# A change to a kernel

A Trainium2 kernel in raw Bass. Each change is traced through the code before it is run; then its result is given, and at the end why.

## The inputs

From the reference program:

~~~python
D_MODEL = 1024
BATCH = 1
SEQ = 512
DEPTH = 2
N_A_LAYERS = DEPTH // 2
N_B_LAYERS = DEPTH - N_A_LAYERS
EPS = 1e-6
CHUNK = 128
A_WIDTH = 2 * D_MODEL
A_GROUP_WIDTH = 256
A_GROUPS = A_WIDTH // A_GROUP_WIDTH
HEAD_DIM = 128
DILATED_GROUPS = ((128, 1), (512, 4), (2048, 16))
N_GROUPS = len(DILATED_GROUPS)
Q_HEADS_PER_GROUP = D_MODEL // HEAD_DIM
KV_HEADS_PER_GROUP = 2
Q_PER_KV = Q_HEADS_PER_GROUP // KV_HEADS_PER_GROUP
N_Q_HEADS = N_GROUPS * Q_HEADS_PER_GROUP
N_KV_HEADS = N_GROUPS * KV_HEADS_PER_GROUP
B_WIDTH = Q_HEADS_PER_GROUP * HEAD_DIM
BAND = 128
DEPTH_2 = 1
CHUNK_2 = 64
LEFT_CHUNKS = 8
BAND_2 = (LEFT_CHUNKS + 1) * CHUNK_2
N_HEADS = 8
HEAD_DIM_2 = 64
D_ATTN = N_HEADS * HEAD_DIM_2
REL_CLIP = 128
D_CONV = 512
CONV_WIDTH = 31
N_BRANCH = 2
D_IN = 3 * D_ATTN + 2 * D_CONV + N_BRANCH * D_MODEL
D_FF = 2816
_drawn_inputs = setup_inputs
def setup_inputs(seed=0):
    out = dict(first_inputs(seed))
    for name, value in second_inputs(seed + 1).items():
        if name != "x":
            out[name + "_2"] = value
    return out
def setup_inputs(seed=0):
    import zlib
    import numpy as np
    out = dict(_drawn_inputs(seed))
    spreads = {}
    factors = {'a_ada_b': 7.431,
     'a_norm_g': 3.946,
     'a_sgu_g': 8.0,
     'a_b_spatial': 8.0,
     'kv_ada_b': 8.0,
     'kv_norm_g': 8.0,
     'k_norm_g': 8.0,
     'b_ada_b': 8.0,
     'b_norm_g': 8.0,
     'b_q_norm_g': 8.0,
     'conv_glu_bias_2': 200.0,
     'conv_ln_b_2': 200.0,
     'ffn2_norm_post_2': 29.016,
     'ffn1_norm_pre_2': 8.0,
     'ffn1_w_gate_2': 3.333,
     'ffn1_w_up_2': 3.123,
     'ffn1_w_down_2': 3.135,
     'ffn1_norm_post_2': 8.0,
     'mix_norm_pre_2': 8.0,
     'gate_bias_2': 8.0,
     'rel_table_2': 8.0,
     'w_attn_out_2': 3.715,
     'conv_dw_b_2': 64.0,
     'conv_ln_g_2': 64.0,
     'mix_norm_post_2': 29.482,
     'ffn2_norm_pre_2': 8.0}
    for name, (base, spread) in spreads.items():
        noise = np.random.default_rng([zlib.crc32(name.encode()), seed]).standard_normal(out[name].shape)
        drawn = base * np.exp(spread * noise) if base else spread * noise
        out[name] = __import__('jax').numpy.asarray(drawn.astype(out[name].dtype))
    for name, factor in factors.items():
        out[name] = (out[name] * factor).astype(out[name].dtype)
    return out
~~~

## The kernel

This version passes the check below. Parts that the changes do not touch are left out, as marked.

~~~python
from contextlib import ExitStack
import numpy as np
import concourse.bass as bass
from concourse import mybir
ALU = mybir.AluOpType
ACT = mybir.ActivationFunctionType
AX = mybir.AxisListType.X
F32 = mybir.dt.float32
F32R = mybir.dt.float32r
P = 128
D = 1024
KD = D // P
T = 512
TT = T // P
EPS = 1e-6
# ... lines 16 to 19 left out
NKV = 2
# ... lines 21 to 50 left out
    done = [sum(m == n for m, _ in order) for n in range(CT)]
# ... lines 52 to 76 left out
        self.eng, self.sem, self.base, self.n, self.i, self.per = eng, sem, 0, 0, None, 0
    def done(self, ins):
        ins.then_inc(self.sem, 1)
        self.n += 1
        at = self.base + self.n
        self.eng.wait_ge(self.sem, at if self.i is None else self.i * self.per + at)
# ... lines 83 to 88 left out
QUAD = P // 4
# ... lines 90 to 112 left out
def build(nc, x, c, a_ada_w, a_ada_b, a_norm_g, a_w_in, a_sgu_g, a_w_spatial, a_b_spatial, a_w_out,
# ... lines 114 to 128 left out
    with ctx:
        KB = 1024
        BASE = 16512
        W0, X0, HH, HL, BH, BL, U = (BASE + k * KB for k in (0, 48, 64, 80, 96, 128, 160))
        END = 229360
        SMALL = END - 3584 - (END - 3584) % 32
        TMP = SMALL - 16 * KB
        TILE = 4 * T
        def at(name, offset, cols, dt=F32, rows=P):
            return nc.alloc_sbuf_tensor_at("s_" + name, [rows, cols], dt, offset=offset)
# ... lines 139 to 144 left out
        b_high = at("b_high", BH, 16 * T, F32R)
        b_low = at("b_low", BL, 16 * T, F32R)
        ident = at("ident", SMALL, P)
        ones = at("ones", SMALL + 512, P)
# ... lines 149 to 152 left out
        tiny = at("tiny", SMALL + 3168, 96)
        acc_sq = at("acc_sq", TMP, T)
        x_sq_out = [at(f"x_sq_out{j}", o, D) for j, o in enumerate((TMP + 2 * TILE, HH))]
        diag = at("diag", TMP + TILE, T)
        rstd = at("rstd", TMP + TILE, T)
        sq = [at(f"sq{j}", TMP + (2 + j) * TILE, T) for j in range(2)]
        n1 = [at(f"n1{j}", TMP + (4 + j) * TILE, T) for j in range(2)]
        xin = at("xin", BH, TT * D)
        ada_w = [at(f"ada_w{j}", BH + 16 * KB + 4 * KB * j, D) for j in range(4)]
        ada0_w = [at(f"ada0_w{j}", o, 2 * D) for j, o in enumerate(
            (BH + 16 * KB, BH + 24 * KB, BL + 16 * KB, BL + 24 * KB, U + 8 * KB))]
        ada0_acc = at("ada0_acc", U + 16 * KB, 2 * D)
        gate_acc = at("gate_acc", U + 8 * KB, D)
        rows = [at(f"rows{j}", TMP + 512 * j, P) for j in range(3)]
        ada_t = [at(f"ada_t{j}", o, KD * QUAD) for j, o in enumerate((TMP + 14 * KB, TMP))]
        c_row = at("c_row", HL, P, rows=KD)
        wsp = at("wsp", U + 24 * KB, AG * P)
        relrow = at("relrow", TMP + 6 * TILE, 3 * P, rows=H2)
# ... lines 171 to 173 left out
        ug = [at(f"ug{j}", U + 8 * KB + j * TILE, T) for j in range(2)]
        zs = [at(f"zs{j}", U + 12 * KB + j * TILE, T) for j in range(2)]
        y32 = [at(f"y32{j}", U + 16 * KB + j * TILE, T) for j in range(2)]
        vs = [at(f"vs{j}", U + 20 * KB + j * TILE, T) for j in range(2)]
        ws = [at(f"ws{j}", U + 24 * KB + j * TILE, T) for j in range(2)]
        ada2_w = [at(f"ada2_w{j}", TMP + 8 * KB + 4 * KB * j, D) for j in range(2)]
        ada2_acc = at("ada2_acc", TMP + 4 * KB, D)
# ... lines 181 to 190 stand in the diff
        yf = [at(f"yf{j}", TMP + (5 + j) * TILE, T) for j in range(2)]
        qT = [[at(f"qT{j}{g}", BH + 16 * KB + (3 * j + g) * TILE, T) for g in range(GROUPS)] for j in range(2)]
        s_row = [at(f"s_row{j}", BH + 28 * KB + j * TILE, T) for j in range(2)]
        pT0 = [at(f"pT0{j}", BL + j * 4 * KB, 4 * 256) for j in range(2)]
        pT12 = [at(f"pT12{j}", BL + 24 * KB + j * 4 * KB, 2 * T) for j in range(2)]
        dist = at("dist", U + 24 * KB, T)
        bias = at("bias", U + 26 * KB, T)
        q_squares = at("q_squares", TMP, GROUPS * T)
        q_sq = [q_squares[:, g * T:(g + 1) * T] for g in range(GROUPS)]
        q_sums = at("q_sums", TMP + 14 * KB, GROUPS * TT * QUAD)
        zb = [at(f"zb{j}", TMP + (3 + j) * TILE, T) for j in range(2)]
        hid_high = [at(f"hid_high{k}", BH + k * TILE if k < 16 else U + (k - 16) * TILE, T, F32R) for k in range(FFK)]
        hid_low = [at(f"hid_low{k}", BL + k * TILE if k < 16 else U + (k - 10) * TILE, T, F32R) for k in range(FFK)]
        sg = [at(f"sg{j}", TMP + 8 * KB + j * TILE, T) for j in range(2)]
        hd = [at(f"hd{j}", TMP + 12 * KB + j * TILE, T) for j in range(2)]
        x_tok = [at(f"x_tok{t}", X0 + t * 4 * KB, D) for t in range(TT)]
        x_keep = at("x_keep", U + 24 * KB, D)
        gain_post = at("gain_post", U + 24 * KB, D)
        gain_pre = at("gain_pre", TMP + 4 * KB, D)
        f_tok = [at(f"f_tok{j}", BH + j * 4 * KB, D) for j in range(2)]
        h_tok = [at(f"h_tok{j}", BH + (8 + j * 4) * KB, D) for j in range(2)]
# ... lines 212 to 233 left out
        acc = [bank("acc0"), bank("acc1")]
        misc = bank("misc")
        sc = [bank("sc0"), bank("sc1"), bank("sc2")]
        tr = [bank("tr"), misc]
# ... lines 238 to 245 left out
        def sem(name):
            return ctx.enter_context(nc.semaphore(name))
# ... lines 248 to 250 left out
        evac = [sem("evac0"), sem("evac1")]
# ... lines 252 to 254 left out
        x_sq, x_rcp, diag_ready, spread_ready = (
            sem(n) for n in ("x_sq", "x_rcp", "diag_ready", "spread_ready"))
# ... lines 257 to 272 left out
        sq_ready, sq_added = sem("sq_ready"), sem("sq_added")
        stat_ready, ms_ready, root_ready = sem("stat_ready"), sem("ms_ready"), sem("root_ready")
        h32_ready, h_high_ready, h_ready = sem("h32_ready"), sem("h_high_ready"), sem("h_ready")
        rows_used = sem("rows_used")
        x2_turned, x_kept, x_tok_set = sem("x2_turned"), sem("x_kept"), sem("x_tok_set")
        gains_landed, eps_ready = sem("gains_landed"), sem("eps_ready")
        f_sq, f_sum, f_root, f_scaled = sem("f_sq"), sem("f_sum"), sem("f_root"), sem("f_scaled")
        x_tok_ready, xt_sq, xt_root = sem("x_tok_ready"), sem("xt_sq"), sem("xt_root")
        h_tok_ready, h_turned = sem("h_tok_ready"), sem("h_turned")
        v_sq, v_ms, v_root = sem("v_sq"), sem("v_ms"), sem("v_root")
# ... lines 283 to 288 stand in the diff
        scores_ready, scores_taken, top_ready = sem("scores_ready"), sem("scores_taken"), sem("top_ready")
        near_taken = sem("near_taken")
        p_ready, p_scaled, p_turned = sem("p_ready"), sem("p_scaled"), sem("p_turned")
        p_stored = [sem("p_stored0"), sem("p_stored1")]
        pv_ready, o_taken = sem("pv_ready"), sem("o_taken")
        qsq_summed, qms_ready, q_root = sem("qsq_summed"), sem("qms_ready"), sem("q_root")
# ... lines 295 to 307 left out
            sem(n) for n in ("p2_turned", "p2_stored", "pv2_ready", "o2_high", "o2_ready"))
        m32_ready, m_high, m_ready = sem("m32_ready"), sem("m_high"), sem("m_ready")
        dist_int, dist_thinned = sem("dist_int"), sem("dist_thinned")
        out_stored = sem("out_stored")
        A_A, A_KV, A_B, SC_K, HGB, HLB = 0, 8, 16, 24, 41, 57
        V_SS, V_MS, V_RT, V_R, V_PART = 0, 4, 8, 12, 24
# ... lines 314 to 319 stand in the diff
                return cols[:, COL[name] + n:COL[name] + n + 1]
            return cols[:, bass.ds(n + COL[name], 1)]
        def kview(w):
            return w.rearrange("(k p) n -> p k n", p=P)
        W = {"a_in": kview(a_w_in[0]), "a_out": kview(a_w_out[0]), "kv": kview(w_kv), "b_in": kview(b_w_in[0]),
             "b_out": kview(b_w_out[0]), "in2": kview(w_in_2[0]), "attn": kview(w_attn_out_2[0]),
# ... lines 326 to 332 left out
        def quarter(t, j):
            return t.rearrange("p (n j i) -> p j n i", j=4, i=QUAD)[:, j]
        def quarter_sums(pe, out, squares, start=True, stop=True):
            for j in range(4):
                rows_j = out[j * QUAD:(j + 1) * QUAD, :].rearrange("p (n i) -> p n i", i=QUAD)
                mm = pe.matmul(rows_j, ones[:, 0:QUAD], quarter(squares, j), start=start, stop=stop, skip_group_check=True)
            return mm
        def first_of(t):
            return t.rearrange("p (n i) -> p n i", i=QUAD)[:, :, 0]
# ... lines 342 to 347 left out
        def _(sp):
# ... lines 349 to 388 left out
            def gains(post, pre=None):
                for dst, src in ((gain_post, post), (gain_pre, pre)):
                    if src is not None:
                        sp.dma_start(dst[:, :], src[0][None, :].broadcast_to([P, D])).then_inc(gains_landed, 16)
# ... lines 393 to 398 left out
            for t in range(TT):
                sp.dma_start(xin[:, t * D:(t + 1) * D], x[0, t * P:(t + 1) * P, :]).then_inc(x_landed, 16)
# ... lines 401 to 406 left out
            sp.dma_start(bsb[:, :].rearrange("p (g t) -> p g t", g=AG),
                         a_b_spatial[0][None, :, :].broadcast_to([P, AG, P])).then_inc(bsb_landed, 16)
# ... lines 409 to 482 left out
        def _(pool):
            own = Chain(pool, pool_own)
            own.done(pool.memset(ident[:, :], 0.0))
            pool.memset(ones[:, :], 1.0).then_inc(consts_ready, 1)
# ... lines 487 to 491 left out
            for k in range(KD):
                if k >= 5:
                    pool.wait_ge(ada0_used, k - 4)
                pool.dma_start(ada0_w[k % 5][:, :], aw[:, k, 0:2 * D]).then_inc(ada0_landed[k % 5], 16)
# ... lines 496 to 500 left out
            for k in range(KD):
                if k >= 4:
                    pool.wait_ge(ada_used, k - 3)
                pool.dma_start(ada_w[k % 4][:, :], aw[:, k, 2 * D:3 * D]).then_inc(ada_landed[k % 4], 16)
# ... lines 505 to 510 left out
            for w, blocks, b0 in ((kv_ada_w, 2, 3), (b_ada_w[0], 3, 5)):
                wv = w.rearrange("(k p) n -> p k n", p=P)
                with pool.Fori(0, blocks) as i:
                    for k in range(KD):
                        pool.wait_ge(ada_used, (i + (b0 - 2)) * KD + (k - 1))
                        pool.dma_start(ada2_w[k % 2][:, :], wv[:, k, bass.ds(i * D, D)]).then_inc(ada2_landed[k % 2], 16)
# ... lines 517 to 538 left out
            def tile_sum():
                pool.wait_ge(conv_step, CONV * CT)
                cy_n = [cy[:, n * T:(n + 1) * T] for n in range(CT)]
                for j in range(2):
                    pool.tensor_tensor(ln[j][:, :], cy_n[2 * j], cy_n[2 * j + 1], ALU.add).then_inc(cy_added, 1)
                pool.wait_ge(cy_added, 2)
                pool.tensor_tensor(ln[0][:, :], ln[0][:, :], ln[1][:, :], ALU.add).then_inc(cy_added, 1)
            tile_sum()
        @block.tensor
        def _(pe):
# ... lines 549 to 568 left out
            def sum_square(n, k):
                pe.wait_ge(sq_ready, KD * (n - 1) + k + 1)
                pe.matmul(misc[:, :], ones[:, :], sq[k % 2][:, :], start=(k == 0), stop=(k == KD - 1))\
                  .then_inc(sq_added, 1)
            def sums(n):
                if n > 0:
                    pe.wait_ge(ms_ready, n)
                if n in PE_NORMS:
                    for k in range(KD):
                        sum_square(n, k)
                else:
                    pe.wait_ge(sq_added, KD * n)
                    pe.matmul(misc[:, :], ones[:, :], acc_sq[:, :], start=True, stop=True).then_inc(stat_ready, 1)
            def ada_sum(table, b, off=0, bank=ob):
# ... lines 583 to 585 left out
                quarter_sums(pe, bank[:, at_:at_ + KD * QUAD], table[:, off:off + D]).then_inc(ada_read, 1)
            pe.wait_ge(consts_ready, 2)
            pe.wait_ge(c_landed, 16)
            pe.transpose(sc[0][:, 0:KD], c_row[:, :], ident[0:KD, 0:KD]).then_inc(c_turned, 1)
# ... lines 590 to 603 left out
            pe.wait_ge(diag_ready, 1)
            pe.matmul(misc[:, :], ones[:, :], diag[:, :], start=True, stop=True).then_inc(spread_ready, 1)
# ... lines 606 to 655 left out
            for n in range(AN):
# ... lines 657 to 664 left out
                for t in range(TT):
                    mm = pe.matmul(sc[1 + j][:, t * P:(t + 1) * P], v_tok[:, n * T + t * P:n * T + (t + 1) * P],
# ... lines 667 to 670 left out
                    pe.wait_ge(ada_used, (n // 4 + 2) * KD)
                    ada_sum(ada2_acc, n // 4 + 3)
            q0, t0 = C0["ao"], T0["ao"] // 2
            for s in range(2):
                chunk(q0 + s)
                product(s, t0, s, tall, 0, b_high, b_low, 0, AN, *((y_ready, 0) if s == 0 else ()))
            with pe.Fori(1, 4) as i:
# ... lines 678 to 696 stand in the diff
                        pe.wait_ge(evac[j], T0["kv"] // 2 + m + 1)
                        if n >= 2:
                            pe.wait_ge(v1_stored, n - 1)
                        for t in range(TT):
                            v_t = v_raw[j][:, t * P:(t + 1) * P] if n < NKV else \
# ... lines 702 to 707 stand in the diff
                        *((h_ready, KD) if m == 0 else ()))
# ... lines 709 to 714 stand in the diff
                b = t % 2
                if b == h == 0:
                    chunk(C0["qz"] + t // 2)
                if h == 0:
                    pe.wait_ge(evac[b], TQ + t // 2)
                for k in range(4 * h, 4 * h + 4):
# ... lines 721 to 724 left out
                    pe.matmul(acc[b][:, :], w_high[:, o:o + P], hi, start=(k == 0), stop=False, skip_group_check=True)
                    pe.matmul(acc[b][:, :], w_high[:, o:o + P], lo, start=False, stop=False, skip_group_check=True)
                    mm = pe.matmul(acc[b][:, :], w_low[:, o:o + P], hi, start=False, stop=(k == KD - 1),
# ... lines 728 to 765 left out
            def square_sums(s):
# ... lines 767 to 770 left out
                quarter_sums(pe, ob[:, 0:GROUPS * TT * QUAD], q_squares[:, :]).then_inc(qsq_summed, 1)
# ... lines 772 to 794 left out
            pe.wait_ge(k_done, KVH)
# ... lines 796 to 940 left out
            def ffn(l):
# ... lines 942 to 960 left out
                if l == 1:
                    gate_up(1, 3)
                    pe.wait_ge(ms_ready, 3)
# ... lines 964 to 1042 left out
            def conv_mean():
                pe.wait_ge(cy_added, 3)
                pe.matmul(sc[2][:, :], ones[:, :], ln[0][:, :], start=True, stop=True).then_inc(ln_sum, 1)
            def conv_squares(n):
# ... lines 1047 to 1049 left out
                quarter_sums(pe, sc[2][:, 0:P], ln[n % 2][:, :], n == 0, n == CT - 1).then_inc(ln_sq_summed, 1)
            for n in range(H2 * TT):
# ... lines 1052 to 1069 left out
                if n == LN_AT + 6:
                    pe.wait_ge(ln_diag, 1)
                    pe.matmul(sc[2][:, :], ones[:, :], ln[2][:, :], start=True, stop=True).then_inc(ln_spread, 1)
# ... lines 1073 to 1097 left out
        def _(act):
            def high_part(q, s, tiles, used=None):
# ... lines 1100 to 1105 left out
                act.activation(w_high[:, part], raw[:, part], ACT.Copy).then_inc(w_high_ready, 1)
# ... lines 1107 to 1111 left out
            def root(n):
                act.wait_ge(ms_ready, n + 1)
                act.activation(n1[1][:, :], n1[0][:, :], ACT.Sqrt).then_inc(root_ready, 1)
            def square(src, j, n, m):
                if not isinstance(m, int) or KD * (n - 1) + m >= 2:
                    act.wait_ge(sq_added, m + (KD * (n - 1) - 1))
                act.activation(sq[j][:, :], src, ACT.Square).then_inc(sq_ready, 1)
            def high_of(src, dst, k, ready, at_least, done, shift=None):
                act.wait_ge(ready, at_least)
                if shift is None:
                    act.activation(seg(dst, k * T, T), src, ACT.Copy).then_inc(done, 1)
                else:
                    act.activation(seg(dst, k * T, T), src, ACT.Identity, bias=shift).then_inc(done, 1)
            for table, names in ((0, ROWS_A), (1, ROWS_B)):
# ... lines 1126 to 1133 left out
                if table == 0:
                    act.wait_ge(c_turned, 1)
                    act.activation(tiny[:, 64:72], sc[0][:, 0:KD], ACT.Silu).then_inc(c_ready, 1)
# ... lines 1137 to 1139 left out
            for k in range(KD):
                act.wait_ge(x_turned, k + 1)
                act.activation(xT[:, k * T:(k + 1) * T], xb[k % 3][:, :], ACT.Copy).then_inc(x_stored, 1)
# ... lines 1143 to 1148 left out
            act.wait_ge(ms_ready, 1)
            act.activation(tiny[:, V_RT:V_RT + 4], tiny[:, V_MS:V_MS + 4], ACT.Sqrt).then_inc(root_ready, 1)
# ... lines 1151 to 1159 left out
            for b in range(4):
                act.wait_ge(half_used, b + 1)
                high_part(b + 1, 0, 0)
                if b == 1:
                    act.wait_ge(wsp_turned, 1)
                    act.activation(wsT[:, 0:512], sc[0][:, :], ACT.Copy)
                    act.activation(wsT[:, 512:1024], tr[0][:, :], ACT.Copy).then_inc(wsT_ready, 1)
# ... lines 1167 to 1173 left out
                for t in range(TT):
# ... lines 1175 to 1178 left out
                    act.activation(sq[t % 2][:, :].rearrange("p (n e) -> p n e", e=P), v_bt, ACT.Square,
                                   accum_out=tiny[:, V_PART + 4 * t + b:V_PART + 4 * t + b + 1]).then_inc(v_sq, 1)
            act.wait_ge(v_ms, 1)
            act.activation(tiny[:, V_RT:V_RT + 4], tiny[:, V_MS:V_MS + 4], ACT.Sqrt).then_inc(v_root, 1)
            q0, t0 = C0["uz"] // 2, T0["uz"]
            with act.Fori(0, 8) as i:
                for j in range(2):
                    next_high(i + q0, j, 4 * i + (t0 + 2 * j))
                    act.wait_ge(tile_ready, 4 * i + (t0 + 2 * j + 1))
                    act.activation(ug[j][:, :], acc[0][:, :], ACT.Gelu_apprx_tanh).then_inc(evac[0], 1)
                    act.wait_ge(tile_ready, 4 * i + (t0 + 2 * j + 2))
                    act.activation(zs[j][:, :], acc[1][:, :], ACT.Silu).then_inc(evac[1], 1)
                    high_of(y32[j][:, :], b_high, 2 * i + j, y32_ready, 2 * i + (j + 1), y_high_ready)
            q0, t0 = C0["ao"] // 2, T0["ao"]
            for i in range(4):
                for s in range(2):
# ... lines 1195 to 1218 stand in the diff
                            act.wait_ge(v1_turned, n - 1)
                        act.activation(v_raw[t][:, :], acc[t][:, :], ACT.Copy).then_inc(evac[t], 1)
                if m < 4:
                    for k in (2 * m, 2 * m + 1):
                        high_of(n1[k % 2][:, :], h_high, k, h32_ready, 2 * KD + k + 1, h_high_ready,
                                shift=ada[:, SHIFT_B + k:SHIFT_B + k + 1])
# ... lines 1225 to 1232 left out
            def store_g0(a, r):
# ... lines 1234 to 1239 left out
                act.activation(pT0[a % 2][:, o:o + n * P], tr[0][:, 0:n * P], ACT.Copy).then_inc(p_stored[0], 1)
# ... lines 1241 to 1251 left out
            def leave(t):
# ... lines 1253 to 1258 left out
                if n < 3:
# ... lines 1260 to 1267 left out
                    act.activation(q_sq[n][:, :].rearrange(order[1], **size), q_n, ACT.Square).then_inc(evac[b], 1)
                else:
                    if s > 1:
                        act.wait_ge(o_taken, s - 1)
                    act.activation(zb[j][:, :], acc[b][:, :], ACT.Silu).then_inc(evac[b], 1)
# ... lines 1273 to 1284 left out
            for s in range(NQ):
                for n in range(4):
                    t = slot_tile(s, n)
                    if n == 3:
                        act.wait_ge(qms_ready, s + 1)
                        act.activation(tiny[:, Q_RT:Q_RT + 12], tiny[:, Q_MS:Q_MS + 12], ACT.Sqrt).then_inc(q_root, 1)
# ... lines 1291 to 1351 left out
            def row_root(name, t):
                act.wait_ge(f_sum, TOK0[name] + t + 1)
                half = name != "wo"
                act.activation(tiny[:, F_RT + t:F_RT + t + 1], tiny[:, F_S + t:F_S + t + 1], ACT.Sqrt,
                               bias=tiny[:, EPS_4:EPS_4 + 1] if half else tiny[:, EPS_1:EPS_1 + 1],
                               scale=(4.0 if half else 1.0) / D).then_inc(f_root, 1)
            def x_squares(name, t):
# ... lines 1359 to 1363 left out
                act.activation(tiny[:, X_RT + t:X_RT + t + 1], tiny[:, X_S + t:X_S + t + 1], ACT.Sqrt,
                               bias=tiny[:, EPS_1:EPS_1 + 1], scale=1.0 / D).then_inc(xt_root, 1)
# ... lines 1366 to 1392 left out
            def x_moves(n):
# ... lines 1394 to 1404 left out
                elif n == 11:
                    act.wait_ge(x_kept, 1)
                    act.activation(x_tok[0][:, :], x_keep[:, :], ACT.Copy).then_inc(x_tok_set, 1)
            def ffn(l):
                q0, t0 = C0[f"gu{l}"] // 2, T0[f"gu{l}"]
                h0 = (l - 1) * FFK
                for n in range(FFK):
# ... lines 1412 to 1428 left out
                    act.activation(hid_high[n][:, :], hd[b][:, :], ACT.Copy).then_inc(hid_high_ready, 1)
# ... lines 1430 to 1442 left out
            for m in range(6):
                next_high(q0 + 2 + m // 2, m % 2, t0 + 8 + 2 * m)
                for t in range(2):
# ... lines 1446 to 1455 left out
                    act.activation(dst, acc[t][:, :], ACT.Copy).then_inc(evac[t], 1)
# ... lines 1457 to 1467 left out
            def output2(m):
                act.wait_ge(pv2_ready, m + 1)
                act.activation(b_high[:, m * T:(m + 1) * T], ob[:, :], ACT.Copy).then_inc(o2_high, 1)
# ... lines 1471 to 1478 left out
            def conv_norm(r):
                if r in (2, 3):
                    for n in (2 * r - 4, 2 * r - 3):
# ... lines 1482 to 1484 left out
                        act.activation(ln[n % 2][:, :], cy[:, n * T:(n + 1) * T], ACT.Square).then_inc(ln_sq_ready, 1)
                elif r == 5:
                    act.wait_ge(ln_ms, 1)
                    act.activation(tiny[:, V_RT:V_RT + 4], tiny[:, V_MS:V_MS + 4], ACT.Sqrt).then_inc(ln_root, 1)
# ... lines 1489 to 1495 left out
                if r in SILU_AT:
                    n = SILU_AT.index(r)
                    act.wait_ge(conv_silu, n + 1)
                    act.activation(conv_out[n][:, :], cy[:, n * T:(n + 1) * T], ACT.Copy, scale=0.5).then_inc(conv_high, 1)
# ... lines 1500 to 1518 left out
            with act.Fori(0, 2) as i:
                for s in range(2):
                    next_high(i + q0, s, 8 * i + (t0 + 4 * s))
                    for j in range(2):
                        n = 4 * i + (2 * s + j)
                        act.wait_ge(m32_ready, n + 1)
                        act.activation(seg(h_high, n * T, T), m32[:, :], ACT.Copy, scale=0.5).then_inc(m_high, 1)
# ... lines 1526 to 1533 left out
        def _(dve):
            own = Chain(dve, dve_own)
# ... lines 1536 to 1550 left out
            def add_square(n, m, j):
                dve.wait_ge(sq_ready, m + (KD * (n - 1) + 1))
                if not isinstance(m, int) or KD * (n - 1) + m > 0:
                    dve.wait_ge(sq_added, m + KD * (n - 1))
                dve.tensor_tensor(acc_sq[:, :], acc_sq[:, :], sq[j][:, :], ALU.add).then_inc(sq_added, 1)
            def mean_square(n):
                if n in PE_NORMS:
                    dve.wait_ge(sq_added, KD * n)
                else:
                    dve.wait_ge(stat_ready, stats_before(n) + 1)
                dve.tensor_scalar(n1[0][:, :], misc[:, :], 1.0 / D, EPS, ALU.mult, ALU.add).then_inc(ms_ready, 1)
            def reciprocal_root(n):
                mean_square(n)
                rstd_of(n)
            def rstd_of(n):
                dve.wait_ge(root_ready, n + 1)
                own.done(dve.reciprocal(rstd[:, :], n1[1][:, :]))
            def apply(hbase, scale, shift, high, low, tiles=range(KD), spread=None, between=None):
                def low_tile(k):
                    dve.wait_ge(h_high_ready, hbase + k + 1)
                    low_k, high_k = low[:, k * T:(k + 1) * T], high[:, k * T:(k + 1) * T].bitcast(F32)
                    if shift is None:
                        dve.tensor_tensor(low_k, n1[k % 2][:, :], high_k, ALU.subtract).then_inc(h_ready, 1)
                    else:
                        dve.scalar_tensor_tensor(out=low_k, in0=n1[k % 2][:, :], scalar=shift(k), in1=high_k,
                                                 op0=ALU.add, op1=ALU.subtract).then_inc(h_ready, 1)
                for k in tiles:
                    if hbase + k >= 2:
                        dve.wait_ge(h_high_ready, hbase + k - 1)
                        dve.wait_ge(h_ready, hbase + k - 1)
                    dve.scalar_tensor_tensor(out=n1[k % 2][:, :], in0=xT[:, k * T:(k + 1) * T], scalar=scale(k),
                                             in1=(rstd if spread is None else spread)[:, :],
                                             op0=ALU.mult, op1=ALU.mult).then_inc(h32_ready, 1)
                    if between is not None:
                        between(k)
                    if k > tiles[0]:
                        low_tile(k - 1)
                low_tile(tiles[-1])
            def ada_columns(b, read, part, bank=ob):
                dve.wait_ge(ada_read, read)
                at_ = ada_half(b) if bank is ob else 0
                dve.transpose(ada_t[part][:, :], bank[:, at_:at_ + KD * QUAD]).then_inc(ada_turned, 1)
# ... lines 1593 to 1599 left out
            def derived_col(n):
                return derived[:, n:n + 1]
            def ada_col(n):
                return ada[:, n:n + 1]
            dve.wait_ge(c_ready, 1)
            def ada0_tile(k, half=None):
# ... lines 1606 to 1610 left out
                else:
                    dve.wait_ge(ada0_used, k)
                    dve.scalar_tensor_tensor(out=ada0_acc[:, part], in0=ada0_w[k % 5][:, part], scalar=ck,
                                             in1=ada0_acc[:, part], op0=ALU.mult, op1=ALU.add).then_inc(ada0_used, 1)
# ... lines 1615 to 1617 left out
            dve.tensor_scalar(tiny[:, V_MS:V_MS + 4], tiny[:, V_SS:V_SS + 4], 1.0 / D, EPS, ALU.mult, ALU.add).then_inc(ms_ready, 1)
            ada0_tile(6)
            dve.wait_ge(root_ready, 1)
            dve.reciprocal(tiny[:, V_R:V_R + 4], tiny[:, V_RT:V_RT + 4]).then_inc(x_rcp, 1)
            dve.wait_ge(x_rcp, 1)
            dve.tensor_tensor(diag[:, :].rearrange("p (t q) -> p t q", t=TT),
                              ident[:, None, :].broadcast_to([P, TT, P]),
                              tiny[:, V_R:V_R + 4].rearrange("p (t q) -> p t q", q=1).broadcast_to([P, TT, P]),
                              ALU.mult).then_inc(diag_ready, 1)
            dve.wait_ge(rows_turned, 1)
            dve.tensor_copy(cols[:, 0:ROW_COUNTS[0]], sc[0][:, 0:ROW_COUNTS[0]]).then_inc(cols_ready, 1)
# ... lines 1629 to 1636 left out
            dve.wait_ge(spread_ready, 1)
# ... lines 1638 to 1648 left out
            apply(0, lambda k: derived_col(A_A + k), lambda k: ada_col(SHIFT_A + k), h_high, h_low,
                  spread=misc, between=first_lows)
            own.done(dve.scalar_tensor_tensor(out=derived[:, SC_K:SC_K + 1], in0=col("k_norm_g"), scalar=float(P) ** -0.5,
                                              in1=col("b_q_norm_g"), op0=ALU.mult, op1=ALU.mult))
            def gate_tile(k):
# ... lines 1654 to 1657 left out
                else:
                    dve.wait_ge(ada_used, k)
                    dve.scalar_tensor_tensor(out=gate_acc[:, :], in0=ada_w[k % 4][:, :], scalar=ck, in1=gate_acc[:, :],
                                             op0=ALU.mult, op1=ALU.add).then_inc(ada_used, 1)
# ... lines 1662 to 1687 left out
            dve.tensor_scalar(tiny[:, V_MS:V_MS + 4], tiny[:, V_SS:V_SS + 4], 1.0 / AW, EPS, ALU.mult, ALU.add).then_inc(v_ms, 1)
            dve.wait_ge(v_root, 1)
            dve.reciprocal(tiny[:, V_R:V_R + 4], tiny[:, V_RT:V_RT + 4]).then_inc(mix_taken, 1)
# ... lines 1691 to 1693 left out
            def ada_tile(b, k):
# ... lines 1695 to 1700 left out
                else:
                    dve.wait_ge(ada_used, (b - 2) * KD + k)
                    dve.scalar_tensor_tensor(out=ada2_acc[:, :], in0=ada2_w[k % 2][:, :], scalar=ck, in1=ada2_acc[:, :],
                                             op0=ALU.mult, op1=ALU.add).then_inc(ada_used, 1)
# ... lines 1705 to 1711 left out
            for i in range(4):
                for m in range(4):
# ... lines 1714 to 1720 left out
                    dve.scalar_tensor_tensor(out=vs[j][:, :].rearrange("p (c e) -> p c e", e=P),
# ... lines 1722 to 1724 left out
                                             op0=ALU.mult, op1=ALU.add).then_inc(mix_taken, 1)
# ... lines 1726 to 1734 left out
                    low_of(y32[j][:, :], b_high, b_low, n, y_high_ready, n + 1, y_ready)
                    if m < 3:
                        ada_tile(i + 3, 2 * m + 1)
            def residual(tq, s, m, gate, bank=None):
                dve.wait_ge(tile_ready, tq)
                x_m = seg(xT, m * T, T)
                dve.scalar_tensor_tensor(out=x_m, in0=(acc[s] if bank is None else bank)[:, :], scalar=seg(ada, m + gate, 1), in1=x_m,
                                         op0=ALU.mult, op1=ALU.add).then_inc(evac[s], 1)
            ada_columns(6, 7, 1)
            dve.wait_ge(ada_cols, 7)
            scale_columns(A_KV, SHIFT_KV + KD, "kv_norm_g")
# ... lines 1746 to 1748 left out
            own.done(dve.memset(ada3_acc[:, :], 0.0))
            for i in range(4):
                for s in range(2):
                    next_low(i + q0, s)
                    dve.wait_ge(ada2_landed[s], 16 * i + (4 * 64 + 16))
                    dve.wait_ge(ada_used, 2 * i + (5 * KD + s))
                    dve.scalar_tensor_tensor(out=ada3_acc[:, :], in0=ada2_w[s][:, :], scalar=seg(tiny, 2 * i + (64 + s), 1),
# ... lines 1756 to 1787 stand in the diff
                row, spare, token = dist[:, 0:256], bias[:, 0:256], bias[:, 0:1]
                own.done(dve.tensor_scalar(bias[:, 1:2].bitcast(i32), token.bitcast(i32), 5, None, ALU.logical_shift_right))
                own.done(dve.tensor_scalar(bias[:, 2:3].bitcast(i32), token.bitcast(i32), QUAD - 1, None, ALU.bitwise_and))
                own.done(dve.scalar_tensor_tensor(out=tiny[:, V_SS:V_SS + 1], in0=bias[:, 2:3].bitcast(i32), scalar=4.0,
                                                  in1=bias[:, 1:2].bitcast(i32), op0=ALU.mult, op1=ALU.add))
                own.done(dve.tensor_scalar(row, row, tiny[:, V_SS:V_SS + 1], None, ALU.subtract))
                own.done(dve.tensor_scalar(spare, row, 0.0, MASKED, ALU.is_gt, ALU.mult))
                own.done(dve.tensor_tensor(spare, spare, row, ALU.add))
                own.done(dve.tensor_scalar(row, row, float(-P), MASKED, ALU.is_lt, ALU.mult))
                dve.tensor_tensor(row, row, spare, ALU.add).then_inc(dist_ready, 1)
                apart, thin = bias[:, DIST_AT[2]:DIST_AT[2] + P], dist[:, DIST_AT[2]:DIST_AT[2] + P]
                own.done(dve.tensor_scalar(thin.bitcast(i32), apart.bitcast(i32), 3, None, ALU.bitwise_and))
                own.done(dve.tensor_scalar(thin, thin.bitcast(i32), 0.0, MASKED, ALU.is_gt, ALU.mult))
                dve.scalar_tensor_tensor(out=thin, in0=apart.bitcast(i32), scalar=-4.0, in1=thin,
# ... lines 1802 to 1807 stand in the diff
                    distances()
# ... lines 1809 to 1814 stand in the diff
                qt = TT - 1 - r
                return qt, min(2, qt + 1) * P, (qt + 1) * QUAD, s_row[r % 2], Q_R + 12 * (a % 2)
            def group_row(a, r, g):
                qt, w0, w, row, qr = row_parts(a, r)
                own_rows = slice(qt * QUAD, (qt + 1) * QUAD)
                for t in range(4):
                    ins = dve.scalar_tensor_tensor(out=row[t * QUAD:(t + 1) * QUAD, w0 + (g - 1) * w:w0 + g * w],
                                                   in0=sc[g][own_rows, t * P:t * P + w],
                                                   scalar=tiny[own_rows, qr + g * TT + t:qr + g * TT + t + 1],
                                                   in1=bias[own_rows, DIST_AT[g]:DIST_AT[g] + w],
                                                   op0=ALU.mult, op1=ALU.add)
                return ins
            def near_row(a, r):
# ... lines 1828 to 1833 left out
                dve.scalar_tensor_tensor(out=row[:, 0:w0], in0=sc[0][:, 256 - w0:256], scalar=tiny[:, qr + qt:qr + qt + 1],
                                         in1=bias[:, 256 - w0:256], op0=ALU.mult, op1=ALU.add).then_inc(near_taken, 1)
# ... lines 1836 to 1952 left out
            def row_sum(name, t):
                dve.wait_ge(f_sq, 2 * (TOK0[name] + t) + 2)
                dve.tensor_tensor(tiny[:, F_S + t:F_S + t + 1], tiny[:, F_P + 2 * t:F_P + 2 * t + 1],
                                  tiny[:, F_P + 2 * t + 1:F_P + 2 * t + 2], ALU.add).then_inc(f_sum, 1)
            def row_update(name, t, parts=1):
# ... lines 1958 to 1961 left out
                for h in range(parts):
                    part = slice(h * (D // parts), (h + 1) * (D // parts))
                    dve.scalar_tensor_tensor(out=x_tok[t][:, part], in0=f_tok[t % 2][:, part],
                                             scalar=tiny[:, F_R + t:F_R + t + 1], in1=x_tok[t][:, part],
                                             op0=ALU.mult, op1=ALU.add).then_inc(x_tok_ready, 1)
# ... lines 1967 to 2006 left out
            def ffn(l):
                q0, t0 = C0[f"gu{l}"] // 2, T0[f"gu{l}"]
                h0 = (l - 1) * FFK
                for n in range(FFK):
# ... lines 2011 to 2015 left out
                    if l == 1:
# ... lines 2017 to 2019 left out
                        dve.tensor_tensor(sg[b][:, :], rstd[:, :], acc[0][:, :], ALU.mult).then_inc(evac[0], 1)
                        dve.wait_ge(tile_ready, t0 + 2 * n + 2)
                        dve.tensor_tensor(hd[b][:, :], rstd[:, :], acc[1][:, :], ALU.mult).then_inc(evac[1], 1)
# ... lines 2023 to 2043 left out
            def first_tap(n):
                dve.wait_ge(evac[0], t0 // 2 + n + 1)
                dve.tensor_scalar(cy[:, n * T:(n + 1) * T], glu[:, n * GW:n * GW + T], col("conv_dw_w_2", n),
                                  col("conv_dw_b_2", n), ALU.mult, ALU.add).then_inc(conv_step, 1)
            def tap(e):
# ... lines 2049 to 2051 left out
                dve.scalar_tensor_tensor(out=cy_n, in0=glu[:, i + n * GW:i + n * GW + T], scalar=col("conv_dw_w_2", i * CT + n),
                                         in1=cy_n, op0=ALU.mult, op1=ALU.add).then_inc(conv_step, 1)
            for m in range(4):
# ... lines 2055 to 2066 left out
                dve.scalar_tensor_tensor(out=glu[:, m * GW + PAD:(m + 1) * GW], in0=mix_bank[m][0][:, :],
                                         scalar=col("conv_glu_bias_2", m), in1=c_sig[m % 2][:, :],
                                         op0=ALU.add, op1=ALU.mult).then_inc(evac[0], 1)
# ... lines 2070 to 2107 left out
            def output2(m):
                dve.wait_ge(o2_high, m + 1)
                dve.tensor_tensor(b_low[:, m * T:(m + 1) * T], ob[:, :],
                                  b_high[:, m * T:(m + 1) * T].bitcast(F32), ALU.subtract).then_inc(o2_ready, 1)
            def conv_norm(r):
                if r in (1, 2):
                    dve.wait_ge(ln_sum, 1)
                    for n in (2 * r - 2, 2 * r - 1):
                        cy_n = cy[:, n * T:(n + 1) * T]
                        dve.scalar_tensor_tensor(out=cy_n, in0=sc[2][:, :], scalar=-1.0 / (CT * P), in1=cy_n,
                                                 op0=ALU.mult, op1=ALU.add).then_inc(ln_mean_ready, 1)
# ... lines 2119 to 2123 left out
                elif r == 6:
                    dve.wait_ge(ln_root, 1)
                    dve.reciprocal(tiny[:, V_R:V_R + 4], tiny[:, V_RT:V_RT + 4]).then_inc(ln_rcp, 1)
# ... lines 2127 to 2137 left out
                if r in SILU_AT:
# ... lines 2139 to 2141 left out
                    dve.scalar_tensor_tensor(out=ln[n % 2][:, :], in0=cy_n, scalar=col("conv_ln_b_2", n), in1=ln[n % 2][:, :],
                                             op0=ALU.add, op1=ALU.mult).then_inc(silu_part, 1)
                    dve.wait_ge(silu_part, n + 1)
                    dve.scalar_tensor_tensor(out=cy_n, in0=cy_n, scalar=col("conv_ln_b_2", n), in1=ln[n % 2][:, :],
                                             op0=ALU.add, op1=ALU.add).then_inc(conv_silu, 1)
# ... lines 2147 to 2174 left out
            with dve.Fori(0, 2) as i:
                for s in range(2):
                    next_low(i + q0, s)
                    for j in range(2):
                        n = 4 * i + (2 * s + j)
                        for t in (1, 0):
                            dve.wait_ge(tile_ready, 2 * n + (t0 + 2 - t))
                            dve.scalar_tensor_tensor(out=branch[t][:, :], in0=seg(gates[t], n * T, T), scalar=1.0,
                                                     in1=outs_bank[j][t][:, :], op0=ALU.add, op1=ALU.mult).then_inc(evac[t], 1)
                        for t in range(2):
                            dve.wait_ge(evac[t], n + (t0 // 2 + 1))
                        dve.tensor_tensor(m32[:, :], branch[0][:, :], branch[1][:, :], ALU.add).then_inc(m32_ready, 1)
# ... lines 2187 to 2218 left out
~~~

## The check

Each version is built for the chip and then run in the instruction-level simulator with its race detector on. The run must end, and the outputs must be finite and agree with the reference within bounds. A version can fail by a data race, a semaphore race, a deadlock, NaN or inf, wrong values, a read of memory that it has not written, or a refusal by the build. The simulator fills memory that was never written with NaN and refuses most reads of bytes that still belong to an earlier tile. The race detector takes semaphore waits and drains, with what follows from them, as order. Queue order serves between TensorE's matmuls and transposes, except in the row-tile case below; on another engine it does not order a compute instruction's write after an earlier compute instruction's read, whatever the distance. It also counts as data races, when nothing orders them, two engines on one PSUM bank and 32-partition quadrant, reads included; two matmuls from different row tiles of one tiling mode into one bank and quadrant; and two Pool instructions in which different Q7 cores both read or both write the same 16 partitions, the cores being counted from each operand's start partition. A wait on an engine's compute instruction covers its earlier compute instructions. Most reads of SBUF or PSUM bytes last written under another tensor's name are refused, padding included.

## Change 1, to the kernel above

~~~diff
--- before.py
+++ after.py
@@ -181,10 +181,10 @@
         ada3_acc = at("ada3_acc", U + 16 * KB, D)
         kT = at("kT", U, KVH * T)
         v1 = at("v1", U + 12 * KB, TT * KVH * P)
-        k_raw = [at(f"k_raw{j}", BH + 16 * KB + j * TILE, T) for j in range(2)]
-        k_sq = [at(f"k_sq{j}", BH + 20 * KB + j * TILE, T) for j in range(2)]
-        k_ms = [at(f"k_ms{j}", BH + 24 * KB + j * TILE, T) for j in range(2)]
-        k_rt = [at(f"k_rt{j}", BH + 28 * KB + j * TILE, T) for j in range(2)]
+        k_raw = [[at(f"k_raw{m}{j}", BH + (16 + 8 * m) * KB + j * TILE, T) for j in range(2)] for m in range(2)]
+        k_squares = at("k_squares", BH + 20 * KB, 2 * T)
+        k_diag = at("k_diag", BH + 28 * KB, 2 * T)
+        token_sums = at("token_sums", TMP + 2 * TILE, 2 * TT * QUAD)
         v_raw = [at(f"v_raw{j}", BL + 16 * KB + j * TILE, T) for j in range(2)]
         y_high = at("y_high", BH, KD * T, F32R)
         y_low = at("y_low", BL + 8 * KB, KD * T, F32R)
@@ -283,6 +283,7 @@
         vs_ready, ws_ready, mix_ready, mix_taken = sem("vs_ready"), sem("ws_ready"), sem("mix_ready"), sem("mix_taken")
         y32_ready, y_high_ready, y_ready = sem("y32_ready"), sem("y_high_ready"), sem("y_ready")
         k_stat, k_ms_ready, k_root, k_done = sem("k_stat"), sem("k_ms_ready"), sem("k_root"), sem("k_done")
+        k_diag_ready, k_spread, rstd_kept = sem("k_diag_ready"), sem("k_spread"), sem("rstd_kept")
         v1_turned, v1_stored = sem("v1_turned"), sem("v1_stored")
         dist_ready, bias_ready = sem("dist_ready"), sem("bias_ready")
         p_cleared = sem("p_cleared")
@@ -314,6 +315,7 @@
         MX, NM, LS, LI = 16, 18, 20, 22
         F_P, F_S, F_RT, F_R, X_S, X_RT, X_R, EPS_1, EPS_4 = 0, 8, 12, 24, 28, 32, 36, 92, 93
         Q_MS, Q_RT, Q_R = 24, 36, 48
+        K_MS, K_RT, K_R = 24, 32, 40
         SHIFT_A, GATE_A, SHIFT_KV, SHIFT_B, GATE_B = 0, 16, 24, 40, 56
         def col(name, n=0):
             if isinstance(n, int):
@@ -678,19 +680,20 @@
                 for s in range(2):
                     chunk(2 * i + (q0 + s))
                     product(s, i + t0, s, tall, 0, b_high, b_low, 0, AN)
-            sums(1)
+            pe.wait_ge(sq_added, KD)
+            quarter_sums(pe, sc[0][:, 0:TT * QUAD], acc_sq[:, :]).then_inc(stat_ready, 1)
             pe.wait_ge(ada_used, 6 * KD)
             ada_sum(ada3_acc, 7)
+            pe.wait_ge(diag_ready, 2)
+            pe.matmul(misc[:, :], ones[:, :], diag[:, :], start=True, stop=True).then_inc(spread_ready, 1)
             def kv_after(m):
                 if m < 3:
                     pe.wait_ge(evac[1], T0["kv"] // 2 + m + 1)
                     if m > 0:
-                        pe.wait_ge(k_ms_ready, 2 * m)
+                        pe.wait_ge(k_ms_ready, m)
                     else:
                         pe.wait_ge(ms_ready, 2)
-                    for j in range(2):
-                        pe.matmul((misc, tr[0])[j][:, :], ones[:, :], k_sq[j][:, :], start=True, stop=True)\
-                            .then_inc(k_stat, 1)
+                    quarter_sums(pe, sc[0][:, 0:2 * TT * QUAD], k_squares[:, :]).then_inc(k_stat, 1)
                 else:
                     for j in range(2):
                         n = 2 * (m - 3) + j
@@ -702,6 +705,16 @@
                                 v_raw[j][:, :].rearrange("p (i t) -> p t i", t=4)[:, t, :]
                             mm = pe.transpose(sc[1 + j][:, t * P:(t + 1) * P], v_t, ident[:, :])
                         mm.then_inc(v1_turned, 1)
+            def k_spreads(m):
+                pe.wait_ge(k_diag_ready, m + 1)
+                if m > 0:
+                    pe.wait_ge(k_done, 2 * m)
+                else:
+                    pe.wait_ge(rstd_kept, 1)
+                    pe.wait_ge(h32_ready, 2 * KD)
+                for j in range(2):
+                    pe.matmul((misc, tr[0])[j][:, :], ones[:, :], k_diag[:, j * T:(j + 1) * T], start=True, stop=True)\
+                        .then_inc(k_spread, 1)
             for m in range(6):
                 chunk(C0["kv"] + m)
                 product(0, T0["kv"] // 2 + m, m % 2, wide, 0, b_high, b_low, 0, KD,
@@ -709,6 +722,8 @@
                 if m > 0:
                     kv_after(m - 1)
                 product(1, T0["kv"] // 2 + m, m % 2, wide, 1, b_high, b_low, 0, KD)
+                if 1 <= m <= 3:
+                    k_spreads(m - 1)
             kv_after(5)
             TQ = T0["qz"] // 2
             def tile_half(t, h):
@@ -1195,24 +1210,29 @@
                     next_high(i + q0, s, 2 * i + (t0 + s))
                     act.wait_ge(evac[s], i + (t0 // 2 + 1))
                     square(seg(xT, (2 * i + s) * T, T), s, 1, 2 * i + s)
-            root(1)
+            act.wait_ge(ms_ready, 2)
+            act.activation(tiny[:, V_RT:V_RT + 4], tiny[:, V_MS:V_MS + 4], ACT.Sqrt).then_inc(root_ready, 1)
             act.wait_ge(tile_ready, TILES_END["ao"])
             for k in range(KD):
                 high_of(n1[k % 2][:, :], b_high, k, h32_ready, KD + k + 1, h_high_ready,
                         shift=ada[:, SHIFT_KV + k:SHIFT_KV + k + 1])
+                if k == 0:
+                    act.wait_ge(spread_ready, 2)
+                    act.activation(rstd[:, :], misc[:, :], ACT.Copy).then_inc(rstd_kept, 1)
             for m in range(6):
                 next_high(C0["kv"] // 2 + m // 2, m % 2, T0["kv"] + 2 * m)
                 if 1 <= m <= 3:
-                    for j in range(2):
-                        act.wait_ge(k_ms_ready, 2 * (m - 1) + j + 1)
-                        act.activation(k_rt[j][:, :], k_ms[j][:, :], ACT.Sqrt).then_inc(k_root, 1)
+                    act.wait_ge(k_ms_ready, m)
+                    act.activation(tiny[:, K_RT:K_RT + 8], tiny[:, K_MS:K_MS + 8], ACT.Sqrt).then_inc(k_root, 1)
                 for t in range(2):
                     act.wait_ge(tile_ready, T0["kv"] + 2 * m + t + 1)
                     if m < 3:
                         if m > 0:
-                            act.wait_ge(k_done, 2 * (m - 1) + t + 1)
-                        act.activation(k_raw[t][:, :], acc[t][:, :], ACT.Copy)
-                        act.activation(k_sq[t][:, :], acc[t][:, :], ACT.Square).then_inc(evac[t], 1)
+                            act.wait_ge(k_stat, m)
+                        if m == 2:
+                            act.wait_ge(k_done, t + 1)
+                        act.activation(k_raw[m % 2][t][:, :], acc[t][:, :], ACT.Copy)
+                        act.activation(k_squares[:, t * T:(t + 1) * T], acc[t][:, :], ACT.Square).then_inc(evac[t], 1)
                     else:
                         n = 2 * (m - 3) + t
                         if n >= 2:
@@ -1756,32 +1776,52 @@
                                              in1=ada3_acc[:, :], op0=ALU.mult, op1=ALU.add).then_inc(ada_used, 1)
                     residual(2 * i + (t0 + s + 1), s, 2 * i + s, GATE_A)
                     add_square(1, 2 * i + s, s)
-            reciprocal_root(1)
+            dve.wait_ge(stat_ready, 1)
+            own.done(dve.transpose(token_sums[:, 0:TT * QUAD], sc[0][:, 0:TT * QUAD]))
+            dve.tensor_scalar(tiny[:, V_MS:V_MS + 4], first_of(token_sums[:, 0:TT * QUAD]), 1.0 / D, EPS, ALU.mult, ALU.add)\
+               .then_inc(ms_ready, 1)
+            dve.wait_ge(root_ready, 2)
+            own.done(dve.reciprocal(tiny[:, V_R:V_R + 4], tiny[:, V_RT:V_RT + 4]))
+            dve.tensor_tensor(diag[:, :].rearrange("p (t q) -> p t q", t=TT),
+                              ident[:, None, :].broadcast_to([P, TT, P]),
+                              tiny[:, V_R:V_R + 4].rearrange("p (t q) -> p t q", q=1).broadcast_to([P, TT, P]),
+                              ALU.mult).then_inc(diag_ready, 1)
             dve.wait_ge(tile_ready, TILES_END["ao"])
-            apply(KD, lambda k: derived_col(A_KV + k), lambda k: ada_col(SHIFT_KV + k), b_high, b_low)
+            dve.wait_ge(spread_ready, 2)
+            apply(KD, lambda k: derived_col(A_KV + k), lambda k: ada_col(SHIFT_KV + k), b_high, b_low, spread=misc)
+            dve.wait_ge(rstd_kept, 1)
             ada_columns(7, 8, 0)
             def kv_after(m):
                 if m < 3:
-                    for j in range(2):
-                        dve.wait_ge(k_stat, 2 * m + j + 1)
-                        dve.tensor_scalar(k_ms[j][:, :], (misc, tr[0])[j][:, :], 1.0 / P, EPS, ALU.mult, ALU.add)\
-                           .then_inc(k_ms_ready, 1)
-                    for j in range(2):
-                        dve.wait_ge(k_root, 2 * m + j + 1)
-                        own.done(dve.reciprocal(k_rt[j][:, :], k_rt[j][:, :]))
-                        n = 2 * m + j
-                        k_n = (kT[:, n * T:(n + 1) * T], k_raw[j][:, :], k_rt[j][:, :])
-                        if n >= NKV:
-                            k_n = (k_n[0].rearrange("p (t i) -> p i t", t=4), k_n[1].rearrange("p (i t) -> p i t", t=4),
-                                   k_n[2].rearrange("p (i t) -> p i t", t=4))
-                        dve.scalar_tensor_tensor(out=k_n[0], in0=k_n[1], scalar=derived_col(SC_K), in1=k_n[2],
-                                                 op0=ALU.mult, op1=ALU.mult).then_inc(k_done, 1)
+                    dve.wait_ge(k_stat, m + 1)
+                    own.done(dve.transpose(token_sums[:, :], sc[0][:, 0:2 * TT * QUAD]))
+                    dve.tensor_scalar(tiny[:, K_MS:K_MS + 8], first_of(token_sums[:, :]), 1.0 / P, EPS, ALU.mult, ALU.add)\
+                       .then_inc(k_ms_ready, 1)
                 else:
                     for j in range(2):
                         n = 2 * (m - 3) + j
                         dve.wait_ge(v1_turned, n + 1)
                         dve.tensor_copy(v1[:, :].rearrange("p (k h d) -> p k h d", h=KVH, d=P)[:, :, n, :],
                                         sc[1 + j][:, :].rearrange("p (k d) -> p k d", d=P)).then_inc(v1_stored, 1)
+            def k_diagonal(m):
+                dve.wait_ge(k_root, m + 1)
+                own.done(dve.reciprocal(tiny[:, K_R:K_R + 8], tiny[:, K_RT:K_RT + 8]))
+                if m > 0:
+                    dve.wait_ge(k_spread, 2 * m)
+                dve.tensor_tensor(k_diag[:, :].rearrange("p (t q) -> p t q", t=2 * TT),
+                                  ident[:, None, :].broadcast_to([P, 2 * TT, P]),
+                                  tiny[:, K_R:K_R + 8].rearrange("p (t q) -> p t q", q=1).broadcast_to([P, 2 * TT, P]),
+                                  ALU.mult).then_inc(k_diag_ready, 1)
+            def k_scaled(m):
+                for j in range(2):
+                    dve.wait_ge(k_spread, 2 * m + j + 1)
+                    n = 2 * m + j
+                    k_n = (kT[:, n * T:(n + 1) * T], k_raw[m % 2][j][:, :], (misc, tr[0])[j][:, :])
+                    if n >= NKV:
+                        k_n = (k_n[0].rearrange("p (t i) -> p i t", t=4), k_n[1].rearrange("p (i t) -> p i t", t=4),
+                               k_n[2].rearrange("p (i t) -> p i t", t=4))
+                    dve.scalar_tensor_tensor(out=k_n[0], in0=k_n[1], scalar=derived_col(SC_K), in1=k_n[2],
+                                             op0=ALU.mult, op1=ALU.mult).then_inc(k_done, 1)
             def distances():
                 i32 = mybir.dt.int32
                 dve.wait_ge(dist_int, 3)
@@ -1802,6 +1842,8 @@
                                          op0=ALU.mult, op1=ALU.add).then_inc(dist_thinned, 1)
             for m in range(6):
                 next_low(C0["kv"] // 2 + m // 2, m % 2)
+                if 2 <= m <= 4:
+                    k_scaled(m - 2)
                 if m > 0:
                     kv_after(m - 1)
                 if m == 4:
@@ -1809,6 +1851,8 @@
                 if m < 4:
                     apply(2 * KD, lambda k: derived_col(A_B + k), lambda k: ada_col(SHIFT_B + k), h_high, h_low,
                           range(2 * m, 2 * m + 2))
+                if 1 <= m <= 3:
+                    k_diagonal(m - 1)
             kv_after(5)
             q0, t0 = C0["qz"] // 2, T0["qz"]
             def row_parts(a, r):
~~~

### Trace

1. Diff, hunk by hunk.
 - Buffers: `k_raw` becomes 2x2 tiles at BH+16, 18, 24, 26 KB. `k_squares` is at BH+20 (4 KB), `k_diag` at BH+28 (4 KB), `token_sums` at TMP+4 KB (1 KB). `k_sq`, `k_ms`, `k_rt` go.
 - Semaphores: `k_diag_ready`, `k_spread`, `rstd_kept`.
 - `tiny` columns K_MS 24, K_RT 32, K_R 40, eight each.
 - PE: norm 1 sums into `sc[0]` by `quarter_sums`, then `diag` is spread into `misc`. K sums go to `sc[0]`, and `k_spreads` writes `misc` and `tr[0]`.
 - ACT: a [P,4] root, a copy `misc` to `rstd` inside the high loop, [P,8] K roots, and K raw and square copies.
 - DVE: transpose, mean, reciprocal, diagonal; `apply(KD, ..., spread=misc)`; `k_diagonal`, `k_scaled`.

2. Space and aliases. `k_raw[0]` covers BH+16..20, `k_squares` 20..24, `k_raw[1]` 24..28, `k_diag` 28..32: no overlap. These bytes also belong to `b_high` tiles 8..15, read by the "ao" products; ACT first writes `k_raw` and `k_squares` after a "kv" `tile_ready`, which is later in PE order, and DVE writes `k_diag` after `k_root`, later still. `token_sums` lies on `sq[0]`. Could DVE overwrite `sq[0]` while its own add reads it? `dve.wait_ge(stat_ready, 1)` follows PE's `pe.wait_ge(sq_added, KD)`, and DVE's eight adds supply that count, so the reads are complete. Closed.

3. Shapes. `quarter_sums(pe, sc[0][:, 0:128], acc_sq)` has n = 4, with output rows 32j..32j+31 holding sums for columns n*128+32j+i. The 32x32 DVE transpose puts token n*128+32j+i at partition 32j+i, column n*32, and `first_of` picks [P,4]. For K, `k_squares` has 1024 columns, n = 8, 256 output columns, [P,8]. The four matmuls share one row tile and write distinct quadrants. `ones` times the diagonal gives each token's reciprocal on every partition. The arithmetic matches the replaced norm.

4. Norm 1 counts. `ms_ready` goes 1 to 2 on DVE, ACT waits 2; `root_ready` goes to 2, DVE waits 2; `diag_ready` to 2, PE waits 2; `spread_ready` to 2, ACT and DVE wait 2. The definition of `stats_before` is left out; the printed norm 0 uses `x_sq` and no `stat_ready`, so a wait of 1 fits. The V_R overwrite after the mixing reads: root 2 depends on DVE's own later `ms_ready` increment, which covers the earlier reads.

5. `diag` and `rstd` share TMP+2 KB. ACT writes `rstd` after `spread_ready` 2, when PE has read `diag`. Later readers use the name `rstd`, and DVE has `dve.wait_ge(rstd_kept, 1)` before `apply(2 * KD, ...)`. Closed for SBUF.

6. Bank `misc` during `apply(KD, ...)`. Two engines read it: DVE through `in1=(rstd if spread is None else spread)[:, :]`, and ACT through `act.activation(rstd[:, :], misc[:, :], ACT.Copy)`. Does anything order these reads? ACT runs `high_of` for k = 0, which waits `h32_ready` 9 and increments `h_high_ready` to 9; then it waits `spread_ready` 2 and copies. So the copy follows DVE's k = 0 read.

7. DVE trips, hbase 8.
 - k = 0: waits 7 and 7 (long met), reads `misc`, `h32_ready` 9.
 - k = 1: `dve.wait_ge(h_high_ready, hbase + k - 1)` is 8, and `h_ready` 8. Both were reached by norm 0. It reads `misc` with no wait on ACT's work in this loop. Then `low_tile(0)` waits `h_high_ready` 9.
 - k = 2: waits `h_high_ready` 9 and `h_ready` 9. The 9th increment comes from the activation before the copy, so the copy is not covered. It reads `misc`.
 - k = 3: waits 10, which comes from `high_of` k = 1, after the copy in ACT order. Ordered.

8. From ACT's side, is the copy held until DVE's k = 1 and k = 2 reads end, or held away from them? Its only waits before the copy are `h32_ready` 9 and `spread_ready` 2. The k = 1 read increments `h32_ready` to 10, which ACT awaits only after the copy. So DVE's k = 1 and k = 2 reads of all 128 partitions of `misc` are unordered with ACT's read of the same bank. The Trainium skill's PSUM page states that ScalarE and VectorE reads on one bank and quadrant collide, read against read included, and the check counts it as a data race. `dve.wait_ge(rstd_kept, 1)` stands after the whole `apply`, too late.

9. Remaining places: K chain. PE `k_spreads(0)` waits `k_diag_ready` 1, `rstd_kept` 1 and `h32_ready` 16, so it overwrites `misc` after both readers. For m = 1 it waits `k_done` 2, for m = 2 it waits 4: the earlier scaled reads are over. `sc[0]` reuse waits `k_ms_ready` m, for m = 0 `ms_ready` 2.

10. ACT K writes: m = 1 waits `k_stat` 1 before `k_squares`; m = 2 waits `k_stat` 2 and `k_done` 1, 2 before `k_raw[0]`. DVE `k_diagonal(1)` waits `k_spread` 2 before rewriting `k_diag`.

11. Deadlock? In trip m, PE does product(0), K sums m-1, product(1), then spreads m-1. DVE does sums m-1, `apply`, then diagonal m-1, and scales m-1 at trip m+1. ACT takes `k_ms_ready` m at the head of trip m, which DVE gives in trip m after PE's product(0), needing evacuations of trip m-1, not of trip m. No cycle on the printed lines; the bodies of `next_high` and `next_low` are left out.

12. `tiny` 24..47 against Q_MS, Q_RT, Q_R: Q writes come after the K chain, whose reads are awaited through `k_root` and `own.done`. Operands are legal: each DVE instruction takes at most one PSUM tensor.

13. Weighing. Values, shapes, counts and space hold. One fault stands: ACT's copy of `misc` is unordered against DVE's reads at k = 1 and k = 2 of the norm 1 apply. It does not depend on left-out lines, as both loops are printed. The forecast is a data race reported as a PSUM bank conflict on `misc`.

Verdict before the run: it fails with a data race (chance of passing: 8 in 100).

### Result

The version failed with a data race.

~~~text
PsumBankConflict: PSUM bank conflict (core 0): Activation READ(misc) and the earlier DVE READ(misc) both use PSUM bank 2, partitions 0-31, and nothing orders them: the earlier instruction is DVE instruction #235 and engine Activation is only synchronized with DVE instructions through #234.
Prior Instruction I-11137 : DVE TensorScalarPtr wait:S[h_ready]>=8 out=[dt.float32@s_n11_72_set:[[512, 128], [1, 512]]] in=[dt.float32@s_xT_52_set+512:[[4096, 128], [1, 512]], dt.float32@s_derived_61_set+9:[[64, 128], [1, 1]], dt.float32@misc_set:[[512, 128], [1, 512]]] op0=AluOpType.mult reverse0=False op1=AluOpType.mult reverse1=False apply_transpose=False is_tensor_scalar_addr=False is_scalar_tensor_tensor=True is_tensor_tensor_scan=False negate_second_output=False  update:S[h32_ready]++1
Current Instruction I-9015 : ACT Activation wait:S[spread_ready]>=2 out=[dt.float32@s_rstd_68_set:[[512, 128], [1, 512]]] in=[dt.float32@misc_set:[[512, 128], [1, 512]], 0, 1, 0] func=ActivationFunctionType.Copy  update:S[rstd_kept]++1
~~~

## Trying a fix

Steps 7 and 8 found it. DVE #235, waiting `h_ready` >= 8 with `derived` offset 9, is the k = 1 read of `misc`; ACT's copy is ordered only through #234. The copy must follow `h32_ready` 16, which `high_of` awaits at k = KD - 1.

~~~diff
--- before.py
+++ after.py
@@ -1217,5 +1217,5 @@
                 high_of(n1[k % 2][:, :], b_high, k, h32_ready, KD + k + 1, h_high_ready,
                         shift=ada[:, SHIFT_KV + k:SHIFT_KV + k + 1])
-                if k == 0:
+                if k == KD - 1:
                     act.wait_ge(spread_ready, 2)
                     act.activation(rstd[:, :], misc[:, :], ACT.Copy).then_inc(rstd_kept, 1)
~~~

At k = 7 `high_of` waits `h32_ready` 16, so all eight DVE reads of `misc` end before the copy. DVE's last low tile needs only `h_high_ready` 16, given before the copy, so its later wait on `rstd_kept` closes no cycle. PE rewrites `misc` only after `rstd_kept`. No count or space changes. The remaining risk is a second fault in the K chain, whose surroundings are partly left out. Chance of passing: 82 in 100.

The patched version passed the check.

The patched version passed, in the simulator and not on a chip. The patch cures the fault: all eight norm 1 reads of `misc` precede the copy. The copy loses its early place in the loop; the rest of the change is kept. "The copy must follow `h32_ready` 16" is too strong: a DVE wait for `rstd_kept` 1 before k = 1 would also order the reads (not run).

## Why change 1 failed

The deciding rule is the check's count of two engines on one PSUM bank and quadrant, reads included. The Trainium skill's PSUM page agrees: ScalarE and VectorE reading one bank and quadrant at once raise `PSUM_COLLISION` and mostly return wrong data, so on a chip these reads could return wrong data when the two overlap. Before the change `apply(KD, ...)` read `rstd` in SBUF, which DVE's own reciprocal wrote.

The trace in hindsight. The forecast was right, and by the reported cause. Steps 6 to 8 decided it, and they hold.

Step 4 rested on `stats_before`, which is left out, and step 11 on the left-out bodies of `next_high` and `next_low`. The patched version keeps the K chain, the `sc[0]` sums and the [P,4] and [P,8] columns, and its pass settles the doubts of steps 2 to 5 and 9 to 12 for the simulator. Step 12 leaves out one read: the last `k_diagonal` product reads the K_R columns of `tiny` after its `k_root` wait and its `own.done`, and `k_diag_ready`, with `k_spread` after it, covers that read. The k = 2 conflict of step 8 is not in the message; the patched version's wait for `h32_ready` 16 before the copy covers it too.

To carry over. When a loop on VectorE starts to read an operand straight from a PSUM bank and ScalarE also copies that bank, count the semaphore values to see which trips' reads end before the copy and which wait for it; reads by two engines of one bank and quadrant need an order as well, in either direction.
